# A change to a kernel

A Trainium2 kernel in raw Bass. Each change is traced through the code before it is run; then its result is given, and at the end why.

## The inputs

From the reference program:

~~~python
D_MODEL = 1024
BATCH = 1
SEQ = 512
DEPTH = 2
N_MEM = 256
EPS = 1e-6
D_MIX = D_MODEL
MLA_HEADS = 8
MLA_NOPE = 64
MLA_ROPE = 32
MLA_V = 64
Q_LORA = 256
KV_LORA = 128
ROPE_THETA = 10000.0
Q_BLOCK = 128
MLA_WIDTH = MLA_HEADS * MLA_V
SG_HEADS = 8
SG_WIDTH = D_MIX - MLA_WIDTH
SG_HEAD_DIM = SG_WIDTH // SG_HEADS
CHUNK = 128
MEM_HEADS = 4
MEM_HEAD_DIM = D_MODEL // MEM_HEADS
D_FF = 2816
CONV_W = 3
IN_COLS = Q_LORA + KV_LORA + MLA_ROPE + 2 * SG_WIDTH
kernel_name = "hybrid_mla_gmlp_memory_convffn_encoder"
_drawn_inputs = setup_inputs
def setup_inputs(seed: int = 0) -> dict:
    key = jax.random.key(seed)
    ks = jax.random.split(key, 32)
    def nrm(k, shape, scale):
        return jax.random.normal(k, shape, jnp.float32) * scale
    def gain(k, shape):
        return 1.0 + 0.02 * jax.random.normal(k, shape, jnp.float32)
    L = DEPTH
    x = nrm(ks[0], (BATCH, SEQ, D_MODEL), 1.0)
    mem = nrm(ks[1], (BATCH, N_MEM, D_MODEL), 1.0)
    positions = (jnp.arange(SEQ, dtype=jnp.int32)[None, :]
                 + jax.random.randint(ks[2], (BATCH, 1), 0, 4096, dtype=jnp.int32))
    return {
        "x": x,
        "mem": mem,
        "positions": positions,
        "norm_mix_g": gain(ks[3], (L, D_MODEL)),
        "w_in": nrm(ks[4], (L, D_MODEL, IN_COLS), D_MODEL ** -0.5),
        "q_norm_g": gain(ks[5], (L, Q_LORA)),
        "w_uq": nrm(ks[6], (L, Q_LORA, MLA_HEADS * (MLA_NOPE + MLA_ROPE)), Q_LORA ** -0.5),
        "kv_norm_g": gain(ks[7], (L, KV_LORA)),
        "w_ukv": nrm(ks[8], (L, KV_LORA, MLA_HEADS * (MLA_NOPE + MLA_V)), KV_LORA ** -0.5),
        "sg_ln_g": gain(ks[9], (L, SG_WIDTH)),
        "sg_ln_b": nrm(ks[10], (L, SG_WIDTH), 0.02),
        "sg_w_s": nrm(ks[11], (L, SG_HEADS, CHUNK, CHUNK), 0.5 * CHUNK ** -0.5),
        "sg_b_s": gain(ks[12], (L, SG_HEADS, CHUNK)),
        "out_norm_mla_g": gain(ks[13], (L, MLA_WIDTH)),
        "out_norm_sg_g": gain(ks[14], (L, SG_WIDTH)),
        "w_out": nrm(ks[15], (L, D_MIX, D_MODEL), D_MIX ** -0.5),
        "norm_mem_g": gain(ks[16], (L, D_MODEL)),
        "mem_norm_g": gain(ks[17], (L, D_MODEL)),
        "w_mq": nrm(ks[18], (L, D_MODEL, D_MODEL), D_MODEL ** -0.5),
        "w_mkv": nrm(ks[19], (L, D_MODEL, 2 * D_MODEL), D_MODEL ** -0.5),
        "w_mo": nrm(ks[20], (L, D_MODEL, D_MODEL), D_MODEL ** -0.5),
        "norm_ffn_g": gain(ks[21], (L, D_MODEL)),
        "w_up": nrm(ks[22], (L, D_MODEL, 2 * D_FF), D_MODEL ** -0.5),
        "conv_w": nrm(ks[23], (L, CONV_W, 2 * D_FF), CONV_W ** -0.5),
        "conv_b": nrm(ks[24], (L, 2 * D_FF), 0.02),
        "w_down": nrm(ks[25], (L, D_FF, D_MODEL), D_FF ** -0.5),
        "final_norm_g": gain(ks[26], (D_MODEL,)),
    }
def setup_inputs(seed=0):
    import zlib
    import numpy as np
    out = dict(_drawn_inputs(seed))
    spreads = {}
    factors = {'q_norm_g': 5.062,
     'sg_ln_g': 8.0,
     'sg_ln_b': 8.0,
     'sg_b_s': 4.974,
     'out_norm_mla_g': 3.748,
     'out_norm_sg_g': 3.893,
     'norm_mem_g': 8.0,
     'mem_norm_g': 8.0,
     'norm_ffn_g': 3.752,
     'conv_b': 3.656,
     'final_norm_g': 2.814}
    for name, (base, spread) in spreads.items():
        noise = np.random.default_rng([zlib.crc32(name.encode()), seed]).standard_normal(out[name].shape)
        drawn = base * np.exp(spread * noise) if base else spread * noise
        out[name] = __import__('jax').numpy.asarray(drawn.astype(out[name].dtype))
    for name, factor in factors.items():
        out[name] = (out[name] * factor).astype(out[name].dtype)
    return out
~~~

## The kernel

This version passes the check below. Parts that the changes do not touch are left out, as marked.

~~~python
import numpy as np
from contextlib import ExitStack
import concourse.bass as bass
from concourse import mybir
F32 = mybir.dt.float32
F32R = mybir.dt.float32r
I32 = mybir.dt.int32
ALU = mybir.AluOpType
ACT = mybir.ActivationFunctionType
AXX = mybir.AxisListType.X
P = 128
DEPTH, SEQ, D, N_MEM = 2, 512, 1024, 256
KD = D // P
TT = SEQ // P
EPS = 1e-6
HEADS, NOPE, ROPE, VD = 8, 64, 32, 64
QK = NOPE + ROPE
Q_LORA, KV_LORA = 256, 128
# ... lines 19 to 21 left out
D_FF = 2816
FT = D_FF // P
SCALE = float(QK) ** -0.5
# ... lines 25 to 27 left out
AHEAD = 3
B_LAT = 0
B_U = B_LAT + 4
B_WV = B_U + 4
B_V = B_WV + 2
# ... lines 33 to 43 left out
BLOCKS = B_DN[1] + 10
assert BLOCKS % SPLIT == 0 and BLOCKS % RAW == 0
MIX, NQ, NKV, MLA, MTOK, MEM, FFN = range(7)
NORM_TILES = (8, 2, 1, 4, 8, 8, 8)
# ... lines 48 to 55 stand in the diff
Y0 = tuple(sum(Y_TILES[:m]) for m in range(N_NORMS + 1))
G_MIX, G_Q, G_KV, G_MLA, G_SG, G_MTOK, G_MEM, G_FFN = 0, 8, 10, 11, 15, 19, 27, 35
# ... lines 58 to 60 left out
GAIN = (G_MIX, G_Q, G_KV, G_MLA, G_MTOK, G_MEM, G_FFN)
# ... lines 62 to 68 left out
GATED_STEPS = ((6, 0), (6, 1), (6, 2), (6, 3))
# ... lines 70 to 74 left out
class Signal:
    def __init__(self, ctx, nc, name, per_layer, start=0):
        self.sem = ctx.enter_context(nc.semaphore(name))
        self.per_layer, self.start = per_layer, start
    def at(self, layer, n, later=0):
        return layer * self.per_layer + (n + self.start + later * self.per_layer)
def encoder_program(nc, blocks_d, xT_d, memT_d, pos_d, par_d, ln_d, fin_d, freq_d, out_d):
    with ExitStack() as ctx:
        def sb(name, shape, dt=F32):
            return ctx.enter_context(nc.sbuf_tensor(name, shape, dt))
        def sig(name, per_layer, start=0):
            return Signal(ctx, nc, name, per_layer, start)
# ... lines 87 to 89 left out
        raw = sb("raw", [P, RAW, BLK])
        w_hi = sb("w_hi", [P, SPLIT, BLK], F32R)
# ... lines 92 to 103 stand in the diff
        pt_hi = (arena[:, 16:20, :], h_hi[:, 0:4, :])
# ... lines 105 to 115 left out
        pm_lo = (h_lo[:, 0:2, :], h_lo[:, 2:4, :])
# ... lines 117 to 130 stand in the diff
        lin = work[:, 14:18, :]
        bn = small[:, 0:24].rearrange("p (a b) -> p a b", a=4)
# ... lines 133 to 140 stand in the diff
        ps = [ctx.enter_context(nc.psum_tensor(f"ps{i}", [P, SEQ], F32)) for i in range(8)]
# ... lines 142 to 145 left out
        lo_done = sig("lo_done", BLOCKS)
# ... lines 147 to 150 left out
        const_done = ctx.enter_context(nc.semaphore("const_done"))
        trig_dve = ctx.enter_context(nc.semaphore("trig_dve"))
        trig_act = ctx.enter_context(nc.semaphore("trig_act"))
# ... lines 154 to 161 left out
        ssq_done = sig("ssq_done", len(WIDE))
        nv_done = sig("nv_done", len(WIDE))
        ln_done = sig("ln_done", len(WIDE))
        r0_done = sig("r0_done", len(WIDE))
        y_done = sig("y_done", Y0[-1])
# ... lines 167 to 176 stand in the diff
        vg_done = sig("vg_done", 4)
        vn_done = sig("vn_done", 4)
        svh_done = sig("svh_done", 4)
        svl_done = sig("svl_done", 4)
# ... lines 181 to 184 left out
        vl_done = sig("vl_done", 4)
# ... lines 186 to 199 stand in the diff
        exp_done = sig("exp_done", HEADS * TT)
# ... lines 201 to 235 left out
        fh_done = sig("fh_done", FT)
# ... lines 237 to 243 stand in the diff
        def k_bank(h):
# ... lines 245 to 265 left out
        def _(gp):
            gp.memset(ones[:, :], 1.0).then_inc(const_done, 1)
            gp.memset(ident[:, :], 0.0).then_inc(const_done, 1)
# ... lines 269 to 282 stand in the diff
                                     ALU.subtract).then_inc(lo_done.sem, 1)
                def lows(b0, n):
                    with gp.Fori(0, n // SPLIT) as i:
                        for r in range(SPLIT):
# ... lines 287 to 329 stand in the diff
            act.sem_inc(used.sem, SPLIT)
            for n in range(DEPTH):
# ... lines 332 to 337 left out
            def hi_and_square(l, m, t, x_tiles, later=0):
# ... lines 339 to 344 left out
                if t >= 3:
                    act.wait_ge(add_done.sem, add_done.at(l, ADD0[m] + t - 2, later))
                act.activation(acc if t == 0 else sq[:, (t - 1) % 2, :], x[:, t, :], ACT.Square)\
                    .then_inc(sq_done.sem, 1)
            act.wait_ge(gain_in[0], 16)
# ... lines 350 to 357 stand in the diff
                    act.wait_ge(s.sem, s.at(l, n))
# ... lines 359 to 365 left out
                def ahead(b, i=0, step=0):
                    if b + AHEAD < BLOCKS:
                        split(b + AHEAD, i, step)
                def block_used(b):
                    need(used, b + 1)
                def squares(m, src, ready, acc_t=acc):
                    n = NORM_COLS[m]
                    for t in range(NORM_TILES[m]):
# ... lines 374 to 376 left out
                        if t >= 3:
# ... lines 378 to 390 stand in the diff
                        if t in blocks:
                            ahead(blocks[t])
                        need(y_done, Y0[m] + t + 1)
                        act.activation(dst(t), sq[:, t % 2, 0:n], ACT.Copy,
                                       scale=par[:, GAIN[m] + t:GAIN[m] + t + 1]).then_inc(nhi_done.sem, 1)
                def small_root(i):
                    act.preload_act_table_set("natural_log_exp_and_others")
                    need(s_v, i + 1)
                    act.activation(sm_r, sm_v, ACT.Ln).then_inc(s_ln.sem, 1)
                    need(s_ln, i + 1)
                    act.activation(sm_r, sm_r, ACT.Exp, scale=-0.5).then_inc(s_r0.sem, 1)
# ... lines 402 to 413 left out
                for j in range(2):
                    act.activation(cq_hi[:, j, :], ps[4 + j][:, :], ACT.Copy, scale=par[:, G_Q + j:G_Q + j + 1])\
                        .then_inc(nhi_done.sem, 1)
                    act.activation((acc, sq[:, 0, :])[j], ps[4 + j][:, :], ACT.Square).then_inc(sq_done.sem, 1)
                squares(NKV, lambda t: lat_kv, lambda t: need(lat_done, 1), acc_t=sq[:, 1, :])
# ... lines 419 to 428 stand in the diff
                act.dma_start(ln_gb.rearrange("p a n -> p (a n)"),
# ... lines 430 to 432 left out
                for t in range(TT):
# ... lines 434 to 437 left out
                    act.activation(v_hi[:, t, :], ps[BB[t]][:, :], ACT.Copy).then_inc(vh_done.sem, 1)
                for t in range(TT):
                    act.activation(u[:, t, :], ps[BA[t]][:, :], ACT.Gelu_apprx_tanh, scale=rs_tok[:, t:t + 1])\
# ... lines 441 to 468 stand in the diff
                    if t == 0 and h >= 2:
# ... lines 470 to 486 left out
                def gate_turned(f):
                    need(sg_turned, f + 1)
                    act.activation(h_hi[:, 4 + f, :], ps[2][:, :], ACT.Copy,
                                   scale=par[:, G_SG + f:G_SG + f + 1]).then_inc(sgh_done.sem, 1)
# ... lines 491 to 499 stand in the diff
                for b in range(B_V + 1, B_V + 4):
                    ahead(b)
                for t in range(TT):
# ... lines 503 to 506 left out
                    act.activation(vt[:, t, :], ps[BA[t]][:, :], ACT.Gelu_apprx_tanh, scale=rs_tok[:, t:t + 1])\
                        .then_inc(vg_done.sem, 1)
# ... lines 509 to 524 stand in the diff
                        copy_sums(h - 1)
                    if t == 2 and h in (2, 4, 6):
                        ahead(B_V + 4 + h // 2)
                    if (h, t) == (7, 0):
                        ahead(B_OUT)
                    if t == 3:
# ... lines 531 to 539 stand in the diff
                        g = SPLIT_STEPS.index((h, t))
                        need(vn_done, g + 1)
                        act.activation(sv_hi[:, g, :], vt[:, g, :], ACT.Copy).then_inc(svh_done.sem, 1)
# ... lines 543 to 580 left out
                for b in range(B_MV, B_MV + 4):
# ... lines 582 to 588 stand in the diff
                for g in range(2):
# ... lines 590 to 592 left out
                def mexps(i):
# ... lines 594 to 596 left out
                    act.activation(em[:, i % 4, :], ps[BM[i % 4]][:, 0:N_MEM], ACT.Exp, bias=nmx[:, i % 4:i % 4 + 1],
                                   scale=ms[:, i % TT:i % TT + 1], accum_out=sums[:, i % 4:i % 4 + 1])\
# ... lines 599 to 638 left out
                def up_group(half, r, i, step):
# ... lines 640 to 645 left out
                    for j in range(2):
                        for s in range(2):
# ... lines 648 to 651 left out
                            act.activation(conv[:, bank + 2 * j + s, :], lin[:, 2 * j + s, :], ACT.Identity,
                                           bias=cb, scale=cw).then_inc(tap1.sem, 1)
# ... lines 654 to 662 left out
                for half in range(2):
# ... lines 664 to 673 left out
                    for b in range(B_DN[half], B_DN[half] + 2 * GROUPS[half]):
                        ahead(b)
# ... lines 676 to 682 stand in the diff
                if t >= 3:
                    act.wait_ge(add_done.sem, add_done.at(DEPTH, t - 2))
                act.activation(sq[:, (t - 1) % 2, :], x[:, t, :], ACT.Square).then_inc(sq_done.sem, 1)
            act.preload_act_table_set("natural_log_exp_and_others")
            act.wait_ge(nv_done.sem, nv_done.at(DEPTH, 1))
# ... lines 688 to 691 left out
        def _(dve):
            pos_i = work[64:128, 2, :].bitcast(I32)
            pos, ang, kt, red = work[64:128, 3, :], work[64:128, 4, :], work[64:128, 5, :], work[64:128, 0, :]
            steps = [0]
# ... lines 696 to 707 stand in the diff
            prep(dve.tensor_scalar(kt, ang, float(1 / TWO_PI), freq[64:128, 2:3], ALU.mult, ALU.add))
            prep(dve.tensor_scalar(kt, kt, ROUND, None, ALU.add))
# ... lines 710 to 721 left out
            def low_and_add(l, m, t, later=0):
# ... lines 723 to 725 left out
                dve.scalar_tensor_tensor(out=h_lo[:, t, :], in0=x[:, t, :], scalar=g, in1=h_hi[:, t, :].bitcast(F32),
                                         op0=ALU.mult, op1=ALU.subtract).then_inc(nlo_done.sem, 1)
                if t >= 1:
                    dve.wait_ge(sq_done.sem, sq_done.at(l, TILE0[m] + t + 1, later))
                    if t >= 2:
                        dve.wait_ge(add_done.sem, add_done.at(l, ADD0[m] + t - 1, later))
# ... lines 732 to 739 stand in the diff
                    dve.wait_ge(sq_done.sem, sq_done.at(l, TILE0[m] + t + 1))
                    if t >= 2:
                        dve.wait_ge(add_done.sem, add_done.at(l, ADD0[m] + t - 1))
                    dve.tensor_tensor(acc[:, 0:n], acc[:, 0:n], sq[:, (t - 1) % 2, 0:n], ALU.add)\
                        .then_inc(add_done.sem, 1)
            def layer_tools(l):
                count = [0]
                def need(s, n):
                    dve.wait_ge(s.sem, s.at(l, n))
                def link(ins):
                    count[0] += 1
                    ins.then_inc(dve_step.sem, 1)
                    dve.wait_ge(dve_step.sem, dve_step.at(l, count[0]))
# ... lines 753 to 764 left out
                def apply(m, src, hi, lo):
# ... lines 766 to 771 left out
                    for t in range(NORM_TILES[m]):
# ... lines 773 to 775 left out
                        dve.scalar_tensor_tensor(out=lo(t), in0=sq[:, t % 2, 0:n],
                                                 scalar=par[:, GAIN[m] + t:GAIN[m] + t + 1], in1=hi(t).bitcast(F32),
                                                 op0=ALU.mult, op1=ALU.subtract).then_inc(nlo_done.sem, 1)
                def small_root(i, out=sm_t):
                    need(s_r0, i + 1)
                    link(dve.tensor_tensor(sm_t, sm_r, sm_r, ALU.mult))
# ... lines 782 to 788 stand in the diff
                    need(ssq_tok, TOK[m] + 1)
# ... lines 790 to 793 left out
                dve.tensor_scalar(sm_v, ps[1][:, 0:TT], 1.0 / D, EPS, ALU.mult, ALU.add).then_inc(s_v.sem, 1)
                newton(MIX)
# ... lines 796 to 802 stand in the diff
                    dve.scalar_tensor_tensor(out=cq_lo[:, j, :], in0=ps[4 + j][:, :], scalar=par[:, G_Q + j:G_Q + j + 1],
                                             in1=cq_hi[:, j, :].bitcast(F32), op0=ALU.mult, op1=ALU.subtract)\
                        .then_inc(nlo_done.sem, 1)
# ... lines 806 to 841 stand in the diff
                                      ALU.subtract).then_inc(kl_done.sem, 1)
                def maximum(i, mm, done, scores, minus_scale):
                    c = slice(i % 4, i % 4 + 1)
                    need(mm, i + 1)
                    link(dve.reduce_max(mx[:, c], scores, AXX))
                    dve.tensor_scalar(nmx[:, c], mx[:, c], minus_scale[:, i % TT:i % TT + 1], None, ALU.mult)\
                        .then_inc(done.sem, 1)
                def recip(i):
                    c = slice(i % 4, i % 4 + 1)
# ... lines 851 to 857 stand in the diff
                    dve.reciprocal(hrec[:, c], hsum[:, c]).then_inc(hrec_done.sem, 1)
# ... lines 859 to 900 left out
                for i in range(HEADS * TT):
# ... lines 902 to 914 left out
                    if (h, t) in STAT_STEPS:
# ... lines 916 to 918 left out
# ... lines 919 to 925 stand in the diff
                            need(ln_in, 16)
                        link(dve.tensor_scalar(vt[:, g, :], vt[:, g, :], mv[:, g, 0:1], sm_t[:, g:g + 1],
                                               ALU.subtract, ALU.mult))
                        link(dve.tensor_tensor(vt[:, g, :], vt[:, g, :], ln_gb[:, 0, :], ALU.mult))
                        dve.tensor_tensor(vt[:, g, :], vt[:, g, :], ln_gb[:, 1, :], ALU.add).then_inc(vn_done.sem, 1)
# ... lines 931 to 936 left out
                    if (h, t) == GATED_STEPS[-1]:
                        link(dve.tensor_tensor(sm_t, mv[:, :, 0], mv[:, :, 0], ALU.mult))
# ... lines 939 to 945 stand in the diff
# ... lines 946 to 974 left out
                for g in range(2):
                    for t in range(4 * g, 4 * g + 4):
                        low_and_add(l, MEM, t)
                    for j in range(4):
                        need(kmh_done, 4 * g + j + 1)
                        dve.tensor_tensor(km_lo[:, 4 * g + j, :], ps[(BB, BA)[g][j]][:, 0:N_MEM],
                                          km_hi[:, 4 * g + j, :].bitcast(F32), ALU.subtract).then_inc(kml_done.sem, 1)
# ... lines 982 to 988 stand in the diff
                for g in range(2):
                    for j in range(4):
                        need(qmh_done, 4 * g + j + 1)
                        dve.tensor_tensor(qm_lo[:, 4 * g + j, :], ps[(BA, BB)[g][j]][:, :],
                                          qm_hi[:, 4 * g + j, :].bitcast(F32), ALU.subtract).then_inc(qml_done.sem, 1)
# ... lines 994 to 1070 left out
                for half in range(2):
# ... lines 1072 to 1076 left out
                    for hf in range(2):
                        residual(B_DN[half] + GROUPS[half] * (hf + 1) - 1, ((BA, BB), (BB, BA))[half][hf], 4 * hf)
                        if half == 1 and hf == 0:
# ... lines 1080 to 1086 stand in the diff
            mean_square(MIX, 4)
            newton(MIX)
            for t in range(KD):
                dve.scalar_tensor_tensor(out=conv[:, t, :], in0=x[:, t, :], scalar=mix_g[:, DEPTH * KD + t:DEPTH * KD + t + 1],
                                         in1=rs, op0=ALU.mult, op1=ALU.mult).then_inc(out_done, 1)
        @block.tensor
        def _(pe):
            pe.wait_ge(const_done, 3)
            def layer(l):
                def need(s, n):
                    pe.wait_ge(s.sem, s.at(l, n))
                def block_ready(b, i=0, step=0):
                    pe.wait_ge(lo_done.sem, l * BLOCKS + i * step + (b + 1))
                def product3(out, a_hi, a_lo, b_hi, b_lo, first, last):
                    pe.matmul(out, a_hi, b_hi, start=first, stop=False)
                    pe.matmul(out, a_hi, b_lo, start=False, stop=False)
                    return pe.matmul(out, a_lo, b_hi, start=False, stop=last)
                def sum_squares(m, bank, acc_t=acc):
                    n = NORM_COLS[m]
                    if NORM_TILES[m] > 1:
                        need(add_done, ADD0[m + 1])
                    else:
                        need(sq_done, TILE0[m] + 1)
                    pe.matmul(ps[bank][:, 0:n], ones[:, :], acc_t[:, 0:n], start=True, stop=True)\
                        .then_inc(ssq_done.sem, 1)
                def token_sums(m, bank):
                    need(add_done, ADD0[m + 1])
                    for t in range(TT):
                        last = pe.matmul(ps[bank][:, t:t + 1], acc[:, P * t:P * t + P], ones[:, 0:1], start=True, stop=True)
                    last.then_inc(ssq_tok.sem, 1)
# ... lines 1117 to 1163 left out
                    return lambda k: need(nlo_done, TILE0[m] + k + 1)
# ... lines 1165 to 1178 stand in the diff
                block_ready(B_WV)
# ... lines 1180 to 1188 left out
                def q_proj(h):
# ... lines 1190 to 1201 left out
                    last.then_inc(qp_mm.sem, 1)
                def k_proj(h):
                    b = B_HEAD[h // 2]
# ... lines 1205 to 1211 stand in the diff
                             True, True).then_inc((used if h % 2 else kp_mm).sem, 1)
                def scores(i):
# ... lines 1214 to 1227 stand in the diff
                        need(ptl_done, i - 1)
# ... lines 1229 to 1317 left out
                project_tokens(B_MV, (4, 5), mt_hi, mt_lo, lambda k: None)
# ... lines 1319 to 1325 stand in the diff
                def mscores(i):
# ... lines 1327 to 1342 left out
                def mattend(h):
# ... lines 1344 to 1346 left out
                    for j in range(2):
                        f = 2 * h + j
                        c = slice((f % 4) * P, (f % 4) * P + P)
                        for k in range(MT):
                            at = 2 * k + f // 4
# ... lines 1352 to 1379 left out
                for half in range(2):
# ... lines 1381 to 1394 left out
                    for hf in range(2):
                        need(scaled, 4 * (g0 + GROUPS[half] - 1 + hf))
# ... lines 1397 to 1403 stand in the diff
def _pack(w, c0, width):
    k = w.shape[0] // (2 * P)
    return w[:, c0:c0 + width].reshape(k, 2, P, width).transpose(0, 2, 1, 3).reshape(k, P, 2 * width)
def _weight_blocks(w_in, w_uq, w_ukv, w_s, w_out, w_mkv, w_mq, w_mo, w_up, w_down):
# ... lines 1408 to 1415 stand in the diff
    out[B_WV, :, 0:HEADS * VD] = ukv[:, :, NOPE:].reshape(KV_LORA, HEADS * VD)
# ... lines 1417 to 1433 left out
    for half in range(2):
        for r in range(GROUPS[half]):
            cols = np.concatenate([w_up[:, 256 * g:256 * g + 256], w_up[:, D_FF + 256 * g:D_FF + 256 * g + 256]], 1)
# ... lines 1437 to 1445 left out
def kernel(**inputs):
# ... lines 1447 to 1457 left out
    half = ROPE // 2
# ... lines 1459 to 1466 stand in the diff
        "memT": np.ascontiguousarray(a["mem"][0].T.reshape(KD, P, N_MEM).transpose(1, 0, 2)),
# ... lines 1468 to 1481 left out
~~~

## The check

Each version is built for the chip and then run in the instruction-level simulator with its race detector on. The run must end, and the outputs must be finite and agree with the reference within bounds. A version can fail by a data race, a semaphore race, a deadlock, NaN or inf, wrong values, a read of memory that it has not written, or a refusal by the build. The simulator fills memory that was never written with NaN and refuses most reads of bytes that still belong to an earlier tile.

## Change 1, to the kernel above

~~~diff
--- before.py
+++ after.py
@@ -48,8 +48,8 @@
 NORM_DIM = (D, Q_LORA, KV_LORA, HEADS * VD, D, D, D)
 NORM_COLS = (SEQ, SEQ, SEQ, SEQ, N_MEM, SEQ, SEQ)
 N_NORMS = len(NORM_TILES)
-WIDE = {m: i for i, m in enumerate((MIX, NKV, MLA, MTOK, FFN))}
-TOK = {m: i for i, m in enumerate((MIX, NQ, MEM))}
+WIDE = {m: i for i, m in enumerate((MIX, NKV, NQ, MLA, MTOK, FFN))}
+TOK = {m: i for i, m in enumerate((MIX, MEM))}
 TILE0 = tuple(sum(NORM_TILES[:m]) for m in range(N_NORMS + 1))
 ADD0 = tuple(sum(n - 1 for n in NORM_TILES[:m]) for m in range(N_NORMS + 1))
 Y_TILES = tuple(0 if m in (MIX, NQ, MEM, FFN) else n for m, n in enumerate(NORM_TILES))
@@ -92,12 +92,13 @@
         w_lo = sb("w_lo", [P, SPLIT, BLK], F32R)
         arena = sb("arena", [P, 32, SEQ], F32R)
         work = sb("work", [P, 18, SEQ])
-        trig = sb("trig", [P, 2, SEQ])
+        turn_q = sb("turn_q", [P, 2, SEQ])
         par = sb("par", [P, NPAR])
         mix_g = sb("mix_g", [P, (DEPTH + 1) * KD])
         freq = sb("freq", [P, 4])
         ones = sb("ones", [P, P])
         ident = sb("ident", [P, P])
+        pairs = sb("pairs", [P, P])
         small = sb("small", [P, 96])
         q_hi, q_lo, k_hi, k_lo = (arena[:, 2 * i:2 * i + 2, :] for i in range(4))
         v_hi, v_lo = arena[:, 8:12, :], arena[:, 12:16, :]
@@ -117,14 +118,14 @@
         hid_hi, hid_lo = arena[:, 0:12, :], arena[:, 12:24, :]
         u = work[:, 0:4, :]
         memT = work[:, 0:4, :].rearrange("p a (b n) -> p (a b) n", b=2)
-        lat_kv, key = work[:, 6, :], work[64:96, 7, :]
+        lat_kv, key = work[:, 6, :], work[64:128, 7, :]
         o_mla = work[:, 4:8, :]
         ln_gb = work[:, 6:8, :]
         acc, sq, nv, r0, rs = work[:, 8, :], work[:, 9:11, :], work[:, 11, :], work[:, 12, :], work[:, 13, :]
         nv_kv = work[:, 14, :]
         e = work[:, 8:11, :]
         em = e.rearrange("p a (b n) -> p (a b) n", b=2)
-        rot = work[:, 11:14, :]
+        qf = work[:, 12:14, :]
         vt = work[:, 14:18, :]
         acc_o, sq_o = work[:, 14, :], work[:, 15:17, :]
         conv = work[:, 0:8, :]
@@ -133,8 +134,8 @@
         mv = small[:, 24:32].rearrange("p (a b) -> p a b", a=4)
         sm_v, sm_r, sm_t = small[:, 32:36], small[:, 36:40], small[:, 40:44]
         mx, nmx, sums, rin = small[:, 44:48], small[:, 48:52], small[:, 52:56], small[:, 56:60]
+        low_score = small[:, 64:68]
         rs_tok = small[:, 60:64]
-        qs, nqs = small[:, 64:68], small[:, 68:72]
         rsum = work[0:64, 11, :]
         hsum, hrec = small[:, 80:88], small[:, 88:96]
         ms, nms = small[:, 72:76], small[:, 76:80]
@@ -167,10 +168,11 @@
         nhi_done = sig("nhi_done", TILE0[-1])
         nlo_done = sig("nlo_done", TILE0[-1])
         ssq_tok = sig("ssq_tok", len(TOK))
-        s_v = sig("s_v", 5)
-        s_ln = sig("s_ln", 5)
-        s_r0 = sig("s_r0", 5)
+        s_v = sig("s_v", 4)
+        s_ln = sig("s_ln", 4)
+        s_r0 = sig("s_r0", 4)
         lat_done = sig("lat_done", 2)
+        key_turned = sig("key_turned", 1)
         kpe_ready = sig("kpe_ready", 1)
         kpe_hi = sig("kpe_hi", 2)
         u_done = sig("u_done", 4)
@@ -186,14 +188,10 @@
         qp_mm = sig("qp_mm", HEADS)
         kp_mm = sig("kp_mm", HEADS // 2)
         qh_done = sig("qh_done", HEADS)
-        pe_copied = sig("pe_copied", 2 * HEADS)
+        qf_done = sig("qf_done", HEADS)
         ql_done = sig("ql_done", HEADS)
-        roped = sig("roped", HEADS)
         kh_done = sig("kh_done", HEADS)
         kl_done = sig("kl_done", HEADS)
-        peh_done = sig("peh_done", HEADS)
-        pel_done = sig("pel_done", HEADS)
-        pool_step = sig("pool_step", 2 * HEADS)
         mrecip_done = sig("mrecip_done", MEM_HEADS * TT)
         score_mm = sig("score_mm", HEADS * TT)
         nmax_done = sig("nmax_done", HEADS * TT)
@@ -237,7 +235,7 @@
         fl_done = sig("fl_done", FT)
         dve_passed = ctx.enter_context(nc.semaphore("dve_passed"))
         pe_passed = ctx.enter_context(nc.semaphore("pe_passed"))
-        N_STEP = 114
+        N_STEP = 77
         dve_step = sig("dve_step", N_STEP)
         def q_bank(h):
             return (4, 6)[h] if h < 2 else 4
@@ -269,14 +267,15 @@
             gp.wait_ge(const_done, 2)
             gp.affine_select(out=ident[:, :], in_=ident[:, :], compare_op=ALU.not_equal, fill=1.0, base=0,
                              pattern=[[-1, P]], channel_multiplier=1).then_inc(const_done, 1)
+            gp.memset(pairs[:, :], 0.0).then_inc(const_done, 1)
+            gp.memset(turn_q[0:64, 0, :], 1.0).then_inc(const_done, 1)
+            gp.wait_ge(const_done, 5)
+            for r in (64, 96):
+                for c in (64, 96):
+                    gp.tensor_copy(pairs[r:r + 32, c:c + 32], ident[r:r + 32, r:r + 32]).then_inc(const_done, 1)
             def layer(l):
                 def need(s, n):
                     gp.wait_ge(s.sem, s.at(l, n))
-                steps = [0]
-                def link(ins):
-                    steps[0] += 1
-                    ins.then_inc(pool_step.sem, 1)
-                    need(pool_step, steps[0])
                 def low(b, i=0, step=0):
                     gp.wait_ge(hi_done.sem, l * BLOCKS + i * step + (b + 1))
                     gp.tensor_tensor(w_lo[:, b % SPLIT, :], raw[:, b % RAW, :], w_hi[:, b % SPLIT, :].bitcast(F32),
@@ -287,43 +286,29 @@
                             low(b0 + r, i, SPLIT)
                     for r in range(n // SPLIT * SPLIT, n):
                         low(b0 + r)
-                def rotate(h):
-                    need(pe_copied, 2 * h + 2)
-                    link(gp.tensor_tensor(rot[64:96, 1, :], rot[64:96, 1, :], trig[64:96, 1, :], ALU.mult))
-                    link(gp.tensor_tensor(rot[64:96, 2, :], rot[64:96, 0, :], trig[64:96, 0, :], ALU.mult))
-                    gp.tensor_tensor(rot[64:96, 2, :], rot[64:96, 2, :], rot[64:96, 1, :], ALU.add)\
-                        .then_inc(roped.sem, 1)
-                def rotated_low(h):
-                    need(peh_done, h + 1)
-                    gp.tensor_tensor(q_lo[64:96, h % 2, :], rot[64:96, 2, :], q_hi[64:96, h % 2, :].bitcast(F32),
-                                     ALU.subtract).then_inc(pel_done.sem, 1)
+                def query_low(h):
+                    need(qh_done, h + 1)
+                    gp.tensor_tensor(q_lo[:, h % 2, :], qf[:, h % 2, :], q_hi[:, h % 2, :].bitcast(F32),
+                                     ALU.subtract).then_inc(ql_done.sem, 1)
                 def gate_low(t):
                     need(svh_done, t + 1)
                     gp.tensor_tensor(sv_lo[:, t, :], vt[:, t, :], sv_hi[:, t, :].bitcast(F32), ALU.subtract)\
                         .then_inc(svl_done.sem, 1)
                 lows(0, B_V + AHEAD)
-                need(lo_done, B_V + AHEAD)
                 for h in range(2):
-                    rotate(h)
-                    rotated_low(h)
-                need(pel_done, 2)
+                    query_low(h)
                 for b in range(B_V + AHEAD, B_V + 7):
                     low(b)
                 for h in range(HEADS):
                     if h % 2 == 1:
                         low(B_V + 7 + h // 2)
                     if h + 2 < HEADS:
-                        need(lo_done, B_V + 7 + (h + 1) // 2)
-                        rotate(h + 2)
+                        query_low(h + 2)
                         if h in (2, 3):
-                            need(roped, h + 3)
                             gate_low(2 * h - 4)
                             gate_low(2 * h - 3)
-                            need(svl_done, 2 * h - 2)
-                        rotated_low(h + 2)
-                        need(pel_done, h + 3)
                 lows(B_OUT + 3, BLOCKS - (B_OUT + 3))
-            with gp.Fori(0, DEPTH) as l:
+            for l in range(DEPTH):
                 layer(l)
         @block.scalar
         def _(act):
@@ -350,8 +335,7 @@
             for t in range(EARLY):
                 hi_and_square(0, MIX, t, t + 1 - 8)
             act.wait_ge(trig_dve, 1)
-            act.activation(trig[64:96, 1, :], work[64:96, 0, :], ACT.Sin).then_inc(trig_act, 1)
-            act.activation(trig[64:96, 0, :], work[96:128, 0, :], ACT.Sin).then_inc(trig_act, 1)
+            act.activation(turn_q[64:128, 0, :], work[64:128, 0, :], ACT.Sin).then_inc(trig_act, 1)
             act.wait_ge(gain_in[1], 16 * DEPTH)
             def layer(l):
                 def need(s, n):
@@ -378,13 +362,13 @@
                             need(add_done, ADD0[m] + t - 2)
                         dst = acc_t if t == 0 else sq[:, (t - 1) % 2, :]
                         act.activation(dst[:, 0:n], src(t), ACT.Square).then_inc(sq_done.sem, 1)
-                def root(m, v=nv):
+                def root(m, v=nv, r=r0):
                     n = NORM_COLS[m]
                     act.preload_act_table_set("natural_log_exp_and_others")
                     need(nv_done, WIDE[m] + 1)
-                    act.activation(r0[:, 0:n], v[:, 0:n], ACT.Ln).then_inc(ln_done.sem, 1)
+                    act.activation(r[:, 0:n], v[:, 0:n], ACT.Ln).then_inc(ln_done.sem, 1)
                     need(ln_done, WIDE[m] + 1)
-                    act.activation(r0[:, 0:n], r0[:, 0:n], ACT.Exp, scale=-0.5).then_inc(r0_done.sem, 1)
+                    act.activation(r[:, 0:n], r[:, 0:n], ACT.Exp, scale=-0.5).then_inc(r0_done.sem, 1)
                 def his(m, dst, blocks={}):
                     n = NORM_COLS[m]
                     for t in range(NORM_TILES[m]):
@@ -419,10 +403,10 @@
                 ahead(B_U)
                 need(kpe_ready, 1)
                 for p in range(2):
-                    act.activation(k_hi[64:96, p, :], rot[64:96, 2, :], ACT.Copy).then_inc(kpe_hi.sem, 1)
+                    act.activation(k_hi[64:128, p, :], ps[7][64:128, :], ACT.Copy).then_inc(kpe_hi.sem, 1)
                 ahead(B_U + 1)
-                small_root(1)
                 root(NKV, nv_kv)
+                root(NQ, nv, acc)
                 his(NKV, lambda t: ckv_hi[:, t, :])
                 ahead(B_U + 2)
                 need(nlo_done, TILE0[NKV] + 1)
@@ -441,28 +425,20 @@
                         .then_inc(u_done.sem, 1)
                 ahead(B_HEAD[0])
                 def q_part(h):
-                    need(qp_mm, h + 1)
-                    act.activation(q_hi[0:64, h % 2, :], ps[q_bank(h)][0:64, :], ACT.Copy).then_inc(qh_done.sem, 1)
-                    if h > 0:
-                        need(pel_done, h)
-                    for k in range(2):
-                        act.activation(rot[64:96, k, :], ps[q_bank(h)][64 + 32 * k:96 + 32 * k, :], ACT.Copy)\
-                            .then_inc(pe_copied.sem, 1)
+                    need(qf_done, h + 1)
+                    act.activation(q_hi[:, h % 2, :], qf[:, h % 2, :], ACT.Copy).then_inc(qh_done.sem, 1)
                 def k_part(h):
                     if h % 2 == 0:
                         need(kp_mm, h // 2 + 1)
                     else:
                         block_used(B_HEAD[h // 2])
                     act.activation(k_hi[0:64, h % 2, :], ps[k_bank(h)][0:64, :], ACT.Copy).then_inc(kh_done.sem, 1)
-                def rotated(h):
-                    need(roped, h + 1)
-                    act.activation(q_hi[64:96, h % 2, :], rot[64:96, 2, :], ACT.Copy).then_inc(peh_done.sem, 1)
                 def exps(i):
                     need(nmax_done, i + 1)
                     if i >= 3:
                         need(turned, i - 2)
-                    act.activation(e[:, i % 3, :], ps[6 + i % 2][:, :], ACT.Exp, bias=nmx[:, i % 4:i % 4 + 1],
-                                   scale=qs[:, i % TT:i % TT + 1], accum_out=hsum[:, i % 8:i % 8 + 1]).then_inc(exp_done.sem, 1)
+                    act.activation(e[:, i % 3, :], ps[6 + i % 2][:, :], ACT.Exp, bias=low_score[:, i % 4:i % 4 + 1],
+                                   scale=-1.0, accum_out=hsum[:, i % 8:i % 8 + 1]).then_inc(exp_done.sem, 1)
                 def turned_hi(i):
                     need(turned, i + 1)
                     h, t = divmod(i, TT)
@@ -491,9 +467,7 @@
                 for h in range(2):
                     q_part(h)
                     k_part(h)
-                    if h == 1:
-                        ahead(B_V)
-                    rotated(h)
+                ahead(B_V)
                 act.preload_act_table_set("natural_log_exp_and_others")
                 exps(0)
                 exps(1)
@@ -509,16 +483,13 @@
                 act.preload_act_table_set("natural_log_exp_and_others")
                 for i in range(HEADS * TT):
                     h, t = divmod(i, TT)
-                    if t == 0 and 1 <= h and h + 1 < HEADS:
-                        rotated(h + 1)
                     if i + 2 < HEADS * TT:
                         exps(i + 2)
                     turned_hi(i)
                     if t == 0 and h == 0:
                         ahead(B_HEAD[1])
-                    if t == 1:
-                        if h + 2 < HEADS:
-                            q_part(h + 2)
+                    if t == 2 and h + 2 < HEADS:
+                        q_part(h + 2)
                     if (h, t) in SQUARE_STEPS:
                         square_output(SQUARE_STEPS.index((h, t)))
                     if t == 2 and h >= 1:
@@ -531,9 +502,9 @@
                         if h + 2 < HEADS:
                             k_part(h + 2)
                     if (h, t) == STAT_STEPS[-1]:
+                        small_root(1)
+                    if (h, t) == GATED_STEPS[-1]:
                         small_root(2)
-                    if (h, t) == GATED_STEPS[-1]:
-                        small_root(3)
                     if (h, t) == (7, 2):
                         gate_turned(0)
                     if (h, t) in SPLIT_STEPS:
@@ -582,7 +553,7 @@
                     ahead(b)
                 values(0)
                 ahead(B_MV + 4)
-                small_root(4)
+                small_root(3)
                 for b in range(B_MV + 5, B_MV + 8):
                     ahead(b)
                 values(1)
@@ -676,7 +647,7 @@
                         if half == 1 and b == B_DN[1] + GROUPS[1]:
                             for t in range(EARLY):
                                 hi_and_square(l, MIX, t, 24 + t + 1, later=1)
-            with act.Fori(0, DEPTH) as l:
+            for l in range(DEPTH):
                 layer(l)
             for t in range(EARLY, KD):
                 act.wait_ge(x_ready.sem, x_ready.at(DEPTH, t + 1 - 8))
@@ -696,12 +667,12 @@
             def prep(ins):
                 steps[0] += 1
                 ins.then_inc(const_done, 1)
-                dve.wait_ge(const_done, 3 + steps[0])
+                dve.wait_ge(const_done, 9 + steps[0])
             def first_tiles(n):
                 dve.wait_ge(x_in[n], 16)
                 dve.sem_inc(x_ready.sem, 2)
             dve.wait_ge(const_in, 32)
-            dve.wait_ge(const_done, 3)
+            dve.wait_ge(const_done, 9)
             first_tiles(0)
             prep(dve.tensor_copy(pos, pos_i))
             prep(dve.tensor_scalar(ang, pos, freq[64:128, 0:1], None, ALU.mult))
@@ -732,8 +703,8 @@
                     dve.tensor_tensor(acc, acc, sq[:, (t - 1) % 2, :], ALU.add).then_inc(add_done.sem, 1)
             for t in range(EARLY):
                 low_and_add(0, MIX, t)
-            dve.wait_ge(trig_act, 2)
-            prep(dve.tensor_scalar(trig[64:96, 1, :], trig[64:96, 1, :], freq[64:96, 1:2], None, ALU.mult))
+            dve.wait_ge(trig_act, 1)
+            prep(dve.tensor_scalar(turn_q[64:128, 0, :], turn_q[64:128, 0, :], freq[64:128, 1:2], None, ALU.mult))
             def adds(l, m, first=1):
                 n = NORM_COLS[m]
                 for t in range(first, NORM_TILES[m]):
@@ -782,7 +753,6 @@
                     link(dve.scalar_tensor_tensor(out=sm_t, in0=sm_t, scalar=-0.5, in1=sm_v, op0=ALU.mult, op1=ALU.mult))
                     link(dve.scalar_tensor_tensor(out=out, in0=sm_t, scalar=1.5, in1=sm_r, op0=ALU.add, op1=ALU.mult))
                 return need, link, mean_square, newton, apply, small_root, count
-            half_turn = [(i + 16) % 32 for i in range(32)]
             def layer(l):
                 need, link, mean_square, newton, apply, small_root, count = layer_tools(l)
                 def token_sums(m):
@@ -796,7 +766,7 @@
                 small_root(0, rs_tok)
                 need(used, B_LAT + 4)
                 dve.tensor_tensor(lat_kv, ps[6][:, :], rs, ALU.mult).then_inc(lat_done.sem, 1)
-                dve.tensor_tensor(key, ps[7][64:96, :], rs[64:96, :], ALU.mult).then_inc(lat_done.sem, 1)
+                dve.tensor_tensor(key, ps[7][64:128, :], rs[64:128, :], ALU.mult).then_inc(lat_done.sem, 1)
                 for j in range(2):
                     need(nhi_done, TILE0[NQ] + j + 1)
                     need(sq_done, TILE0[NQ] + j + 1)
@@ -806,36 +776,34 @@
                 adds(l, NQ)
                 need(lat_done, 2)
                 dve.sem_inc(dve_passed, 1)
-                link(dve.stream_shuffle(rot[64:96, 1, :], key, half_turn))
-                link(dve.tensor_tensor(rot[64:96, 1, :], rot[64:96, 1, :], trig[64:96, 1, :], ALU.mult))
-                link(dve.tensor_tensor(rot[64:96, 2, :], key, trig[64:96, 0, :], ALU.mult))
-                dve.tensor_tensor(rot[64:96, 2, :], rot[64:96, 2, :], rot[64:96, 1, :], ALU.add)\
-                    .then_inc(kpe_ready.sem, 1)
-                link(dve.tensor_tensor(qs, rs_tok, rs_tok, ALU.mult))
-                token_sums(NQ)
-                link(dve.scalar_tensor_tensor(out=sm_v, in0=ps[4][:, 0:TT], scalar=1.0 / Q_LORA, in1=qs,
-                                              op0=ALU.mult, op1=ALU.mult))
-                dve.tensor_scalar(sm_v, sm_v, EPS, None, ALU.add).then_inc(s_v.sem, 1)
+                dve.tensor_tensor(key, key, turn_q[64:128, 0, :], ALU.mult).then_inc(key_turned.sem, 1)
+                link(dve.tensor_scalar(nv, nv, EPS / SCALE ** 2, None, ALU.mult))
                 mean_square(NKV, 5, nv_kv)
+                need(ssq_done, WIDE[NQ] + 1)
+                dve.scalar_tensor_tensor(out=nv, in0=ps[4][:, :], scalar=1.0 / (Q_LORA * SCALE ** 2), in1=nv,
+                                         op0=ALU.mult, op1=ALU.add).then_inc(nv_done.sem, 1)
+                need(kpe_hi, 2)
                 for p in range(2):
-                    need(kpe_hi, p + 1)
-                    link(dve.tensor_tensor(k_lo[64:96, p, :], rot[64:96, 2, :], k_hi[64:96, p, :].bitcast(F32),
+                    link(dve.tensor_tensor(k_lo[64:128, p, :], ps[7][64:128, :], k_hi[64:128, p, :].bitcast(F32),
                                            ALU.subtract))
-                small_root(1)
-                link(dve.scalar_tensor_tensor(out=qs, in0=sm_t, scalar=SCALE, in1=rs_tok, op0=ALU.mult, op1=ALU.mult))
-                link(dve.tensor_scalar(nqs, qs, -1.0, None, ALU.mult))
                 newton(NKV, nv_kv)
                 apply(NKV, lambda t: lat_kv, lambda t: ckv_hi[:, t, :], lambda t: ckv_lo[:, t, :])
+                need(r0_done, WIDE[NQ] + 1)
+                link(dve.tensor_tensor(rs, acc, acc, ALU.mult))
+                link(dve.scalar_tensor_tensor(out=rs, in0=rs, scalar=0.5, in1=nv, op0=ALU.mult, op1=ALU.mult))
+                link(dve.scalar_tensor_tensor(out=rs, in0=rs, scalar=-1.5, in1=acc, op0=ALU.add, op1=ALU.mult))
+                link(dve.tensor_tensor(turn_q[:, 1, :], turn_q[:, 0, :], rs, ALU.mult))
                 for t in range(TT):
                     need(vh_done, t + 1)
                     dve.tensor_tensor(v_lo[:, t, :],
                                       ps[BB[t]][:, :], v_hi[:, t, :].bitcast(F32), ALU.subtract)\
                         .then_inc(vl_done.sem, 1)
                 def q_part(h):
-                    need(qh_done, h + 1)
-                    need(pe_copied, 2 * h + 2)
-                    dve.tensor_tensor(q_lo[0:64, h % 2, :], ps[q_bank(h)][0:64, :], q_hi[0:64, h % 2, :].bitcast(F32),
-                                      ALU.subtract).then_inc(ql_done.sem, 1)
+                    need(qp_mm, h + 1)
+                    if h >= 2:
+                        need(ql_done, h - 1)
+                    dve.tensor_tensor(qf[:, h % 2, :], ps[q_bank(h)][:, :], turn_q[:, 1, :], ALU.mult)\
+                        .then_inc(qf_done.sem, 1)
                 def k_part(h):
                     need(kh_done, h + 1)
                     dve.tensor_tensor(k_lo[0:64, h % 2, :], ps[k_bank(h)][0:64, :], k_hi[0:64, h % 2, :].bitcast(F32),
@@ -851,7 +819,9 @@
                     need(mexp_done, i + 1)
                     dve.reciprocal(rin[:, c], sums[:, c]).then_inc(mrecip_done.sem, 1)
                 def amax(i):
-                    maximum(i, score_mm, nmax_done, ps[6 + i % 2][:, :], nqs)
+                    need(score_mm, i + 1)
+                    dve.tensor_reduce(low_score[:, i % 4:i % 4 + 1], ps[6 + i % 2][:, :], AXX, ALU.min)\
+                        .then_inc(nmax_done.sem, 1)
                 def recip_sums(h):
                     need(exp_done, TT * h + TT)
                     c = slice(4 * (h % 2), 4 * (h % 2) + 4)
@@ -919,7 +889,7 @@
                         if c == TT - 1:
                             dve.tensor_scalar(sm_v, mv[:, :, 1], EPS, None, ALU.add).then_inc(s_v.sem, 1)
                     if (h, t) == NORM_STEPS[0]:
-                        small_root(2)
+                        small_root(1)
                     if (h, t) in NORM_STEPS:
                         g = NORM_STEPS.index((h, t))
                         if g == 0:
@@ -939,7 +909,7 @@
                         dve.scalar_tensor_tensor(out=sm_v, in0=sm_t, scalar=EPS, in1=mv[:, :, 1], op0=ALU.add,
                                                  op1=ALU.add).then_inc(s_v.sem, 1)
                     if (h, t) == (7, 0):
-                        small_root(3)
+                        small_root(2)
                         for c in range(TT):
                             dve.tensor_scalar(u[:, c, :], u[:, c, :], sm_t[:, c:c + 1], None, ALU.mult)\
                                 .then_inc(sg_normed.sem, 1)
@@ -982,7 +952,7 @@
                 values_lo(0)
                 token_sums(MEM)
                 dve.tensor_scalar(sm_v, ps[0][:, 0:TT], 1.0 / D, EPS, ALU.mult, ALU.add).then_inc(s_v.sem, 1)
-                small_root(4)
+                small_root(3)
                 link(dve.tensor_scalar(ms, sm_t, MEM_SCALE, None, ALU.mult))
                 link(dve.tensor_scalar(nms, sm_t, -MEM_SCALE, None, ALU.mult))
                 values_lo(1)
@@ -1080,7 +1050,7 @@
                             for t in range(EARLY):
                                 low_and_add(l, MIX, t, later=1)
                 assert count[0] == N_STEP, count[0]
-            with dve.Fori(0, DEPTH) as l:
+            for l in range(DEPTH):
                 layer(l)
             need, link, mean_square, newton, apply, small_root, count = layer_tools(DEPTH)
             adds(DEPTH, MIX, EARLY)
@@ -1165,14 +1135,16 @@
                 def latent_sums():
                     need(lat_done, 2)
                     need(nlo_done, TILE0[NQ] + 2)
-                    token_sums(NQ, 4)
+                    need(key_turned, 1)
+                    pe.matmul(ps[7][:, :], pairs[64:128, :], key, start=True, stop=True).then_inc(kpe_ready.sem, 1)
                     sum_squares(NKV, 5, acc_t=sq[:, 1, :])
+                    sum_squares(NQ, 4)
                 def mixers_norm():
                     need(x_ready, 0)
                     sum_squares(MIX, 0)
                     token_sums(MIX, 1)
                 project(B_LAT, BB, h_hi, h_lo, normed(MIX),
-                        cols=[slice(0, 128), slice(128, 256), slice(256, 384), slice(320, 416)],
+                        cols=[slice(0, 128), slice(128, 256), slice(256, 384), slice(320, 448)],
                         between=mixers_norm)
                 need(s_v, 1)
                 project_tokens(B_U, BA, h_hi, h_lo, lambda k: None, between=latent_sums)
@@ -1205,7 +1177,7 @@
                     wh, wl = halves(b, BLK)
                     c = slice(4 * P + (h % 2) * NOPE, 4 * P + (h % 2) * NOPE + NOPE)
                     if h >= 2:
-                        need(ql_done, h + 1)
+                        need(qf_done, h + 1)
                     else:
                         need(vl_done, 2 * h + 2)
                     product3(ps[k_bank(h)][0:NOPE, :], wh[:, 0, c], wl[:, 0, c], ckv_hi[:, 0, :], ckv_lo[:, 0, :],
@@ -1214,14 +1186,14 @@
                     h, t = divmod(i, TT)
                     if t == 0:
                         need(kl_done, h + 1)
-                        need(pel_done, h + 1)
+                        need(ql_done, h + 1)
                     if i == 0:
                         need(kl_done, 2)
                     if i >= 2:
                         need(exp_done, i - 1)
                     c = slice(P * t, P * t + P)
-                    product3(ps[6 + i % 2][:, :], q_hi[0:QK, h % 2, c], q_lo[0:QK, h % 2, c],
-                             k_hi[0:QK, h % 2, :], k_lo[0:QK, h % 2, :], True, True).then_inc(score_mm.sem, 1)
+                    product3(ps[6 + i % 2][:, :], q_hi[:, h % 2, c], q_lo[:, h % 2, c],
+                             k_hi[:, h % 2, :], k_lo[:, h % 2, :], True, True).then_inc(score_mm.sem, 1)
                 def turn(i):
                     need(exp_done, i + 1)
                     if i >= 2:
@@ -1319,7 +1291,7 @@
                 need(kml_done, 8)
                 token_sums(MEM, 0)
                 project_tokens(B_MV + 4, (6, 7), mt_hi, mt_lo, lambda k: None)
-                need(s_v, 5)
+                need(s_v, 4)
                 project(B_MQ, BA, h_hi, h_lo, normed(MEM), tile_mm=mq_mm)
                 need(vml_done, 4)
                 project(B_MQ + 4, BB, h_hi, h_lo, lambda k: None, tile_mm=mq_mm)
@@ -1397,7 +1369,7 @@
                         project(B_DN[half] + GROUPS[half] * hf, ((BA, BB), (BB, BA))[half][hf], hid_hi, hid_lo,
                                 (lambda k: need(fl_done, 2 * g0 + k + 1)) if hf == 0 else (lambda k: None),
                                 blocks=GROUPS[half])
-            with pe.Fori(0, DEPTH) as l:
+            for l in range(DEPTH):
                 layer(l)
             pe.wait_ge(add_done.sem, add_done.at(DEPTH, KD - 1))
             pe.matmul(ps[4][:, :], ones[:, :], acc, start=True, stop=True).then_inc(ssq_done.sem, 1)
@@ -1408,8 +1380,11 @@
     out = np.zeros((BLOCKS, P, BLK), np.float32)
     c3 = Q_LORA + KV_LORA + ROPE
     for k in range(2):
-        out[B_LAT:B_LAT + 4, :, 512 * k:512 * k + c3] = \
-            w_in[:, 0:c3].reshape(4, 2, P, c3)[:, k]
+        w = w_in[:, 0:c3].reshape(4, 2, P, c3)[:, k]
+        at = 512 * k + c3
+        out[B_LAT:B_LAT + 4, :, 512 * k:at] = w
+        out[B_LAT:B_LAT + 4, :, at:at + ROPE // 2] = w[:, :, c3 - ROPE // 2:]
+        out[B_LAT:B_LAT + 4, :, at + ROPE // 2:at + ROPE] = w[:, :, c3 - ROPE:c3 - ROPE // 2]
     out[B_U:B_U + 4] = _pack(w_in, c3, SG)
     out[B_V:B_V + 4] = _pack(w_in, c3 + SG, SG)
     ukv = w_ukv.reshape(KV_LORA, HEADS, NOPE + VD)
@@ -1459,8 +1434,9 @@
     inv = np.float32(10000.0) ** (-np.arange(half, dtype=np.float32) / np.float32(half))
     freq = np.zeros((P, 4), np.float32)
     freq[64:, 0] = np.tile(inv, 4)
-    freq[64:80, 1], freq[80:96, 1] = -1.0, 1.0
-    freq[96:, 2], freq[96:, 3] = 0.25, np.pi / 2
+    freq[64:, 1] = 1.0
+    freq[96:112, 1] = -1.0
+    freq[64:96, 2], freq[64:96, 3] = 0.25, np.pi / 2
     arrays = {
         "blocks": blocks,
         "xT": np.ascontiguousarray(a["x"][0].T.reshape(KD, P, SEQ).transpose(1, 0, 2)),
~~~

### Trace

1. Hunks in order.
- WIDE gains NQ (MIX 0, NKV 1, NQ 2), TOK loses it.
- `trig` becomes `turn_q`; new `pairs` [128,128]; `key` widens to partitions 64:128.
- `rot` becomes `qf` = work[:,12:14]; `low_score` takes the bytes of `qs`.
- s_v, s_ln, s_r0 go 5 to 4; new `key_turned`, `qf_done`; rope signals go; N_STEP 114 to 77.
- GpSimd builds `pairs` and turn_q[0:64,0]; `query_low` replaces the rotation; several `need` lines go.
- All `Fori` layer loops become `range`.
- ScalarE: one Sin; `root(NQ, nv, acc)`; k_hi[64:128] from ps[7]; q_hi from qf; Exp with scale -1.
- VectorE: const_done base 9; key turned; Newton step for NQ into `rs`; turn_q[:,1]; min reduce.
- TensorE: pairs matmul into ps[7]; sum_squares(NQ, 4); scores over 128 rows.
- Host: swapped rope columns; new freq table.

2. const_done. Increments: ones 1, ident memset 2, affine_select 3, pairs memset, turn_q memset (5), four copies (9). `gp.wait_ge(const_done, 5)` needs all five, since VectorE adds nothing before its own wait for 9; that wait needs all nine. Both close by count.
TensorE keeps `pe.wait_ge(const_done, 3)`. Before the change only ones, ident and affine_select could bring the value to 3, because VectorE waited for 3 before its prep increments. Now three instructions can raise the value past 2 before the wait for 5. Does queue order settle which lands first? The Trainium skill, GPSIMD Engine Reference, states that consecutive Pool instructions are no barrier between Q7 cores. A core starts the next instruction while others still work on the previous one, and completion gates only a waiter on that instruction's semaphore. Whether 3 can then be met by a memset with `ident` unfinished is the doubt: one wait, several possible increments. It is the first instruction TensorE executes.
The data itself is covered transitively. The pairs matmul has `need(key_turned, 1)`, raised by VectorE after its wait for 9. Transposes through `ident` come later still. Any exposure is the semaphore, not the bytes.

3. pairs copies. Four writes to disjoint blocks, read from `ident` after the wait for 5. Start partitions are 64 and 96, same in and out, SBUF only. Result: out[c] for c in 64..127 is key[64+c%32] + key[96+c%32], and rows 0:64 are zero. lhsT and rhs both start at partition 64 with K=64; the output is one bank of 512 fp32. Shapes agree.

4. Counts. Links removed: 3 rotation, qs 1, token sum 1, small_root 3, qs/nqs 2, and 32 in `maximum` through `amax`: 42. Added: nv 1, Newton 3, turn_q 1: 5. 114 − 42 + 5 = 77, equal to N_STEP. s_v increments: MIX, stat, gated, MEM = 4, with small_root indices 0..3 on both engines. ssq_done order on TensorE is MIX, NKV, NQ, as WIDE; nv_done and r0_done follow the same order. TOK[MEM]+1 = 2 matches two token_sums.

5. ps[7] and ps[4]. The pairs matmul overwrites ps[7] after `need(lat_done, 2)`, which covers VectorE's read. ScalarE reads it after `need(kpe_ready, 1)`; VectorE reads after `need(kpe_hi, 2)`, so the two readers do not overlap. ps[4] is overwritten after `need(nlo_done, TILE0[NQ] + 2)` and `need(add_done, ADD0[m + 1])`, which follow the ScalarE copies and squares. Its reader has `need(ssq_done, WIDE[NQ] + 1)`. The k projection for h=1 waits vl_done 4, issued on VectorE after the linked k_lo writes.

6. acc and nv. `root(NQ, nv, acc)` writes acc after nv_done 3, which follows ssq_done 3, the matmul that read acc. VectorE reads acc after r0_done 3. The in-place scale of `nv` is linked before its use. Whether `nv` still holds mean square plus EPS of MIX after `newton(MIX)` is in lines left out. If so, nv = (ssq/256 + EPS·nv_mix)/SCALE², and its inverse root is SCALE · rs_mix · rstd of the normed latent, as the old `qs`. The Newton result is (0.5·v·r² − 1.5)·r, the negative root, so scores come negated; exp(−s + min s) is the stable softmax.

7. rs overwrite. `link(dve.tensor_tensor(rs, acc, acc, ALU.mult))` follows `apply(NKV)`, which reads rs. Its nlo_done instruction waits on the ScalarE copy, which waits `need(y_done, ...)`, so the rs read has finished; the VectorE wait line in `apply` is left out.

8. Rope values. Partitions 64:96 carry cos (phase π/2), 96:112 −sin, 112:128 +sin. Latent columns 320:448 give rope at 64:96 and swapped halves at 96:128. The key sum is k1·cos − k2·sin, then k2·cos + k1·sin, duplicated in both quadrants. Contracting q·cos and swapped q·(∓sin) against the duplicate gives rotated q · rotated k. The old code read ps[q_bank][96:128] as the swapped query, so the weights supply it.

9. qf = r0 and rs bytes. h=0,1: written after the linked turn_q[:,1] product. h≥2: `need(ql_done, h - 1)` covers GpSimd's read, and through qh_done ScalarE's. q_hi[h%2] for head h+2 is written at (h, t=2), after exps(4h+4), which waits nmax_done and so score_mm 4h+5; scores of head h are done. q_lo follows through qh_done. q_proj(h≥2) reuses bank 4; its wait is left out, and if it names ql_done that still follows qf_done. Old ScalarE placement was t==1, new t==2; a cycle would need TensorE's unseen order, so none is shown. low_score slot i%4 is rewritten after score_mm i+1, which needs exp_done i−1.

10. GpSimd waits removed: lo_done, pe_copied, peh_done, pel_done, pool_step, roped, svl_done. Remaining neighbours write w_lo, q_lo, sv_lo and read raw, qf, vt: disjoint, each signalling its own semaphore. Across layers, turn_q[:,1] and key are rewritten long after their readers; turn_q[:,0] is only read.

11. Weighing. Counts, values and data orderings close where the lines are printed. The one open item is step 2: `pe.wait_ge(const_done, 3)` was left at 3 while two increments with no wait between them joined the third, and it is met at the very start of the run. If the detector takes increments from the GpSimd queue as ordered, the run should pass, the riskiest access being the `pairs` read closed by `need(key_turned, 1)`. Lesser risks sit in unseen waits around bank 4 and `rs`, and 512 more bytes per partition. The forecast leans to a semaphore race on const_done.

Verdict before the run: it fails with a semaphore race (chance of passing: 42 in 100).

### Result

The version passed the check. It also gave the right result on a Trainium2 chip.

## Why change 1 passed

A near version failed with a data race:

~~~text
PsumBankConflict: PSUM bank conflict (core 0): DVE READ(ps7) and the earlier Activation READ(ps7) both use PSUM bank 7, partitions 64-95, and nothing orders them: the earlier instruction is Activation instruction #42 and engine DVE is only synchronized with Activation instructions through #41.
Prior Instruction I-421 : ACT Activation out=[dt.float32r@arena_set+1051136:[[16384, 64], [1, 512]]] in=[dt.float32@ps7_set+32768:[[512, 64], [1, 512]], 0, 1, 0] func=ActivationFunctionType.Copy  update:S[kpe_hi]++1
[cut]
~~~

From that version to this one:

~~~diff
--- before.py
+++ after.py
@@ -783,6 +783,6 @@
                 dve.scalar_tensor_tensor(out=nv, in0=ps[4][:, :], scalar=1.0 / (Q_LORA * SCALE ** 2), in1=nv,
                                          op0=ALU.mult, op1=ALU.add).then_inc(nv_done.sem, 1)
+                need(kpe_hi, 2)
                 for p in range(2):
-                    need(kpe_hi, p + 1)
                     link(dve.tensor_tensor(k_lo[64:128, p, :], ps[7][64:128, :], k_hi[64:128, p, :].bitcast(F32),
                                            ALU.subtract))
~~~

The easiest place to break is bank `ps[7]`, which this change gives two readers: ScalarE's `act.activation(k_hi[64:128, p, :], ps[7][64:128, :], ACT.Copy)` and VectorE's subtract into `k_lo[64:128, p, :]`. Before the change both read `rot[64:96, 2, :]` in SBUF, where `need(kpe_hi, p + 1)` per trip was enough.

The rule comes from the Trainium skill, PSUM — Partial Sum Buffer: two engines on one bank × quadrant at once collide, a read against a read included, and colliding readers mostly get wrong data. The message agrees with it.

In the near version the trip p=0 waits only for kpe_hi 1, so VectorE reads `ps[7]` while the second copy may still run. The message shows this: DVE is synchronized "through #41", and #42 (I-421, updating `kpe_hi`) is unordered. Its output offset 1051136 is 64·16384 + 5·512, partition 64 of tile 5 of `arena`, so it is the p=1 copy into `k_hi`. `need(kpe_hi, 2)` before the loop waits for both copies and closes it.

The other doubt, `pe.wait_ge(const_done, 3)`, guards no data alone. `gp.wait_ge(const_done, 2)` puts the `ones` memset before any third increment, and the `pairs` matmul has `need(key_turned, 1)`, behind VectorE's wait for 9. The check raised nothing there, and the chip run gave the right result.

The trace in hindsight. Step 2 found "one wait, several possible increments" for `pe.wait_ge(const_done, 3)`, and step 11 ranked it first: "The forecast leans to a semaphore race". It assumed the check would flag the wait, although step 2 had itself closed the data: "covered transitively". The line stands in the passing version. The printed code showed it harmless to the data: all three increments follow `gp.wait_ge(const_done, 2)`, so `ones` is finished, and TensorE reads `pairs` only behind VectorE's wait for 9. `turn(i)` starts with `need(exp_done, i + 1)`, which lies behind that wait too, though the transposes through `ident` themselves are in lines left out. GpSimd's copies read `ident` behind their own wait for 5. Why the detector accepted the wait, no message says.

Step 5 closed the real risk with `need(kpe_hi, 2)`, but step 11 named `pairs` as riskiest instead.

Step 3 holds: its "same in and out" speaks of start partitions, and each copy keeps its partitions. Step 9 holds on the reuse of `q_hi`: `exps(4h+4)` waits for nmax_done 4h+5, so all scores of head h are done. In step 4, 114 − 42 + 5 = 77 also recounts.

To carry over. When a change moves a buffer read by both ScalarE and VectorE from SBUF into a PSUM bank, check that the second engine waits for all of the first engine's reads of that bank × quadrant. Before calling a wait with several possible increments a fault, check whether each increment it does not count is ordered after the wait or after the increments it counts, and which bytes it alone guards.
